# A change to a kernel

A Trainium2 kernel in raw Bass. Each change is traced through the code before it is run; then its result is given, and at the end why.

## The inputs

From the reference program:

~~~python
D_MODEL = 2048
BATCH = 1
SEQ = 256
DEPTH = 1
DEC_BATCH = 8
DEC_SEQ = 4
PAST_LEN = 2048
PAGE_SIZE = 128
N_HEADS = 8
HEAD_DIM = 128
ATTN_WIDTH = N_HEADS * HEAD_DIM
IDX_HEADS = 16
IDX_DIM = 64
TOPK_MAX = 256
CONV_WIDTH = D_MODEL // 2
CONV_K = 3
D_FF = 4 * D_MODEL
N_BUCKETS = 32
MAX_DISTANCE = 128
Q_BLOCK = 64
EPS = 1e-6
SPLITS = (ATTN_WIDTH, ATTN_WIDTH, ATTN_WIDTH,
          IDX_HEADS * IDX_DIM, IDX_DIM, IDX_HEADS,
          CONV_WIDTH, CONV_WIDTH, CONV_WIDTH,
          D_MODEL, D_MODEL)
N_IN = sum(SPLITS)
kernel_name = "hybrid_dsa_shortconv_gated_step"
_drawn_inputs = setup_inputs
def setup_inputs(seed: int = 0) -> dict:
    key = jax.random.key(seed)
    ks = jax.random.split(key, 20)
    n_pages = PAST_LEN // PAGE_SIZE
    n_pool = (DEC_BATCH * n_pages * 5) // 4
    nrm = lambda k, shape, scale: jax.random.normal(k, shape, jnp.float32) * scale
    page_table = jax.random.permutation(ks[0], n_pool)[:DEC_BATCH * n_pages].reshape(DEC_BATCH, n_pages).astype(jnp.int32)
    return {
        "x_prompt": nrm(ks[1], (BATCH, SEQ, D_MODEL), 1.0),
        "x_sample": nrm(ks[2], (DEC_BATCH, DEC_SEQ, D_MODEL), 1.0),
        "cache_k": nrm(ks[3], (DEPTH, n_pool, PAGE_SIZE, N_HEADS, HEAD_DIM), 1.0),
        "cache_v": nrm(ks[4], (DEPTH, n_pool, PAGE_SIZE, N_HEADS, HEAD_DIM), 1.0),
        "cache_kidx": nrm(ks[5], (DEPTH, n_pool, PAGE_SIZE, IDX_DIM), 1.0),
        "state_conv": nrm(ks[6], (DEPTH, DEC_BATCH, CONV_K - 1, CONV_WIDTH), 1.0),
        "page_table": page_table,
        "rel_bias": nrm(ks[7], (N_BUCKETS, N_HEADS), 0.1),
        "norm_mix_g": 1.0 + nrm(ks[8], (DEPTH, D_MODEL), 0.01),
        "w_in": nrm(ks[9], (DEPTH, D_MODEL, N_IN), D_MODEL ** -0.5),
        "conv_w": nrm(ks[10], (DEPTH, CONV_K, CONV_WIDTH), CONV_K ** -0.5),
        "w_pa": nrm(ks[11], (DEPTH, ATTN_WIDTH, D_MODEL), ATTN_WIDTH ** -0.5),
        "w_pb": nrm(ks[12], (DEPTH, CONV_WIDTH, D_MODEL), CONV_WIDTH ** -0.5),
        "w_o": nrm(ks[13], (DEPTH, D_MODEL, D_MODEL), D_MODEL ** -0.5),
        "norm_mlp_g": 1.0 + nrm(ks[14], (DEPTH, D_MODEL), 0.01),
        "w_mlp_in": nrm(ks[15], (DEPTH, D_MODEL, D_FF), D_MODEL ** -0.5),
        "w_mlp_out": nrm(ks[16], (DEPTH, D_FF, D_MODEL), D_FF ** -0.5),
        "norm_final_g": 1.0 + nrm(ks[17], (D_MODEL,), 0.01),
    }
def setup_inputs(seed=0):
    import zlib
    import numpy as np
    out = dict(_drawn_inputs(seed))
    spreads = {}
    factors = {'rel_bias': 42.596,
     'norm_mix_g': 3.937,
     'norm_mlp_g': 37.381,
     'norm_final_g': 31.854,
     'cache_k': 4.249,
     'cache_v': 4.803,
     'cache_kidx': 4.708}
    for name, (base, spread) in spreads.items():
        noise = np.random.default_rng([zlib.crc32(name.encode()), seed]).standard_normal(out[name].shape)
        drawn = base * np.exp(spread * noise) if base else spread * noise
        out[name] = __import__('jax').numpy.asarray(drawn.astype(out[name].dtype))
    for name, factor in factors.items():
        out[name] = (out[name] * factor).astype(out[name].dtype)
    return out
~~~

## The kernel

This version passes the check below. Parts that the changes do not touch are left out, as marked.

~~~python
from contextlib import ExitStack
import concourse.bass as bass
from concourse import mybir
ALU = mybir.AluOpType
ACT = mybir.ActivationFunctionType
F32 = mybir.dt.float32
I32 = mybir.dt.int32
F32R = mybir.dt.float32r
U32 = mybir.dt.uint32
AX_X = mybir.AxisListType.X
P = 128
D = 2048
KT = D // P
SEQ = 256
DB, DT = 8, 4
NS = DB * DT
# ... lines 17 to 19 left out
IH, ID = 16, 64
# ... lines 21 to 23 left out
PAST, PS = 2048, 128
# ... lines 25 to 43 left out
WI0 = KI0 + ID
# ... lines 45 to 48 left out
KW = ID + IH
SEGS = [QI0, Q0, K0, V0, CX0, CC0, CB0]
CONST_P = [("ident", P), ("rs", 4 * P), ("rall", P), ("s32", NS), ("b4", P), ("ok4", 4),
           ("iota", NPG), ("tpos", 1), ("nd", DT), ("lo", NB), ("npos", DT), ("par", 1)]
CONST_E = [("onehot", TW), ("amask", DB * P), ("causal", 3 * P), ("pgsel", P), ("r8", 1)]
KP, VP = 15, 31
# ... lines 55 to 88 left out
def build(nc, I, O):
    with ExitStack() as ctx:
# ... lines 91 to 120 left out
        scw = sb("scw", [P, PAST + 4])
# ... lines 122 to 136 left out
        kiN = sb("kiN", [P, 3, ID])
        sp = sb("sp", [P, 2, H, NS])
        qs2 = sb("qs2", [P, DB, IH, DT])
# ... lines 140 to 146 left out
        rbr = sb("rbr", [P, DT, H])
# ... lines 148 to 169 left out
        sc2 = scw[0:2 * NS, 0:W2]
        vals, pos2 = scw[0:2 * NS, W2 + 2:W2 + 2 + TOPK], scw[0:2 * NS, W2 + 2 + TOPK:W2 + 2 + 2 * TOPK]
        bval, bpos = scw[0:NS, W2 + 2 + 2 * TOPK:W2 + 2 + 3 * TOPK], scw[0:NS, W2 + 2 + 3 * TOPK:W2 + 2 + 4 * TOPK]
        oneb = view(scw, 0, [UNITS, NB])
        eq, eqp = view(scw, 0, [UNITS, NPG]), view(scw, UNITS * NPG, [UNITS, NPG])
        eqn = view(scw, 0, [DT, TOPK], NS)
        pT = scw[:, 768:768 + 3 * P]
        lps = [scw[:, a:a + 3 * P] for a in (1152, 1536)]
        xin, xs = view(kvf, 0, [2, D]), view(uv, 0, [D], NS)
        dg = view(scw, 512, [3, P])
# ... lines 180 to 195 left out
        Amat = view(scw, 1024, [DB, P], 2 * NS)
        Wc = view(zf, 4096, [DB, 2 * NS])
# ... lines 198 to 200 left out
        wiT = scw[0:IH, 0:TOK]
# ... lines 202 to 209 left out
        rl, rln = view(uv, 0, [2, 2, 512]), uv[0:ID, 2048:2048 + NS]
# ... lines 211 to 219 left out
        def const(name, rows=P):
            where, t = (CP, cp) if name in CP else (CE, ce)
            a, n = where[name]
            return t[0:rows, a:a + n]
        PM = ctx.enter_context(nc.psum_tensor("PM", [P, 8, 512], F32))
        S = {n: ctx.enter_context(nc.semaphore(n)) for n in (
            "x_in consts_in early_in wk_in rb_in small_in gains_in state_in qs_copied snew_done snew_relu "
# ... lines 227 to 232 left out
            "pscore_done pscore_relu pscore_acc kp_turned kp_copied sscore_done sscore_relu scomb_done scomb_added "
# ... lines 234 to 267 left out
        def _(eng):
# ... lines 269 to 293 left out
            eng.dma_start(rbr[:].rearrange("p a b -> p (a b)"),
                          I["rel_bias"][0:DT, :].rearrange("(o a) b -> o (a b)", o=1).to_broadcast([P, DT * H])).then_inc(S["small_in"], 16)
            for t in range(DT):
                eng.dma_start(pti[t:NS:DT, :], I["page_table"]).then_inc(S["small_in"], 16)
# ... lines 298 to 326 left out
            for half in range(2):
                c = slice(D // 2 * half, D // 2 * half + D // 2)
                eng.wait_ge(S["yv_ready"], half + 1)
                eng.dma_start(O["y_prompt"][0:P, c], ynat[:, 0, c]).then_inc(S["y_out"], 16)
            for half in range(2):
                c = slice(D // 2 * half, D // 2 * half + D // 2)
                if half == 0:
# ... lines 334 to 339 left out
        def _(pe):
            def bank(i, a=0, n=512, rows=P, r0=0):
                return PM[r0:r0 + rows, i, a:a + n]
# ... lines 343 to 345 left out
            def win_half(p, half, after=None):
                if half == 0 and p >= 2:
                    evac_done(pe, p - 1)
                for j in range(4):
                    low_done(pe, UNIT * p + 4 * half + j)
                    if p == 0:
                        pe.wait_ge(S["gl_ready"], CK * half + 2 * j + 2)
                    elif p == RAW:
                        pe.wait_ge(S["hl_ready"], CK * half + 2 * j + 2)
                    th, tl = (uH, uL) if p < RAW else (hH, hL)
                    for o in range(2):
                        out = bank(2 * (p % 2) + o, 0, TOK)
                        for n in range(2):
                            k = CK * half + 2 * j + n
# ... lines 360 to 442 left out
            def kiwi_turn(j):
                if j == 1:
# ... lines 445 to 447 left out
                    pe.matmul(bank(4, 0, DB), const("pgsel", NPG), ptTf[:], start=True, stop=True).then_inc(S["prow_sum"], 1)
                elif j == 3:
                    pe.wait_ge(S["ident_in"], 16)
                    pe.wait_ge(S["prow_ready"], 1)
                    for i, (a, n) in enumerate(tok_tiles):
                        m = transpose(bank(4, ID * i, ID, n), kiT[0:ID, a:a + n])
                    for i, (a, n) in enumerate(tok_tiles):
                        m = transpose(bank(4, 3 * ID + IH * i, IH, n), wiT[:, a:a + n])
                    m.then_inc(S["win_turned"], 1)
            win_half(2, 0, kiwi_turn)
            win_half(2, 1)
            def bias_table():
                pe.wait_ge(S["rbk_ready"], 1)
                pe.matmul(bank(6, 0, TW), rbw, const("onehot")[0:NB, :],
                          start=True, stop=True).then_inc(S["tab_done"], 1)
            def wc_turn():
                pe.wait_ge(S["amat_ready"], 1)
                for j in range(DB):
                    m = transpose(bank(6, 2 * NS * j, 2 * NS), Amat[:, j, :])
                m.then_inc(S["wc_turned"], 1)
            def prompt_scores(h):
                if h % 4 == 0:
                    pe.wait_ge(S["win_evac"], h // 4 + 1)
                if h == 0:
                    pe.wait_ge(S["kin_copied"], 2)
                    pe.wait_ge(S["wi_copied"], 3)
                    pe.wait_ge(S["hl_ready"], KT)
                else:
                    pe.wait_ge(S["pscore_relu"], h)
                for a, n in ((0, P), (P, SEQ)):
                    for e in range(2):
                        r = ID * e
                        m = pe.matmul(bank(5 - e, a, n), qiT[r:r + ID, h // 2, a % SEQ:a + P], kiT[r:r + ID, 0:n], start=True, stop=True)
                        if a:
                            m.then_inc(S["pscore_done"], 1)
            def scores_at(half):
                def after(j):
                    at = 4 * half + j
                    if at == 7:
                        wc_turn()
                    elif at:
                        prompt_scores(2 * at - 2)
                return after
            win_half(3, 0, scores_at(0))
            win_half(3, 1, scores_at(1))
            def turn_keys(b):
                pe.wait_ge(pages_in[b], 16)
                for c in range(2):
                    at = 2 * b + c
                    if at < 2:
                        pe.wait_ge(S["wc_copied"], 1)
                    else:
                        pe.wait_ge(S["kp_copied"], at - 1)
                    for g in range(4):
                        m = transpose(bank(6 + c, g * P, P), rawk[b][:, 4 * c + g, :])
                    m.then_inc(S["kp_turned"], 1)
            def scores(b):
                pe.wait_ge(S["kp_copied"], 2 * b + 2)
                q = qs2[:, b].rearrange("p h t -> p (h t)")
                for c in range(2):
                    if b:
                        pe.wait_ge(S["sscore_relu"], 2 * b - 1 + c)
                    for e in range(2):
                        r, o = ID * e, ID * (e ^ c)
                        m = pe.matmul(PM[o:o + ID, 4 + c, :], q[r:r + ID, :], kiP[r:r + ID, b % 2, 512 * c:512 * c + 512],
                                      start=True, stop=True)
# ... lines 514 to 521 stand in the diff
                if b + 2 < DB:
                    turn_keys(b + 2)
                if b:
                    combine(b - 1)
            def samples(j):
                if j == 0:
                    prompt_scores(14)
                    turn_keys(1)
                    pe.wait_ge(S["wc_copied"], 1)
                    pe.wait_ge(S["qs_copied"], 4)
                    pe.wait_ge(S["pscore_relu"], IH)
# ... lines 533 to 550 stand in the diff
                    pe.matmul(bank(5, 0, NPG), const("rall", NS), ptf[:], start=True, stop=True).then_inc(S["spread_done"], 1)
            turn_keys(0)
            prompt_scores(12)
# ... lines 554 to 560 stand in the diff
            pe.wait_ge(S["ptw_read"], 1)
            for quad in range(2):
                for i in range(4):
                    m = transpose(bank(4 + quad, i * P, P, NS), qT[:, 4 * quad + i, SEQ:TOK])
                m.then_inc(S["qn_turned"], 1)
            win_half(8, 1)
            pe.wait_ge(S["qn_copied"], 2)
            pe.wait_ge(S["tab_copied"], 1)
            for half in range(2):
                pe.matmul(bank(6 + half), const("rall", NS), qn[:, 512 * half:512 * half + 512],
                          start=True, stop=True).then_inc(S["q_wide"], 1)
            pairs(9, KP - 1)
            def picked(j):
                if j == 0:
                    pe.wait_ge(S["comb_ready"], 1)
                    for s in range(4):
                        m = pe.matmul(bank(4, 0, UNITS), const("rs", NS)[:, s * P:s * P + P], comb[:, 0:UNITS, s],
                                      start=(s == 0), stop=(s == 3))
                    m.then_inc(S["spread_done"], 1)
            win_half(KP - 1, 0, picked if PICK == 0 else None)
            win_half(KP - 1, 1, picked if PICK == 1 else None)
            def oneb_turn(g):
                pe.wait_ge(S["oneb_ready"], g + 1)
                if g >= 2:
                    pe.wait_ge(S["oneb_copied"], g - 1)
                for i in range(4):
                    m = transpose(bank(4 + g % 2, i * P, P), scw[:, (4 * g + i) * P:(4 * g + i) * P + P])
                m.then_inc(S["oneb_turned"], 1)
            win_half(KP, 0)
            win_half(KP, 1)
            oneb_turn(0)
            win_half(KP + 1, 0)
            oneb_turn(1)
            oneb_turn(2)
            win_half(KP + 1, 1)
            oneb_turn(3)
            def bias_at(j):
                if j == 0:
                    pe.wait_ge(S["oneb_copied"], 4)
                    pe.wait_ge(S["rbk_ready"], 5)
                    for s in range(4):
                        m = pe.matmul(bank(4, 0, 1), const("rs", NS)[:, s * P:s * P + P], comb[:, UNITS, s:s + 1],
                                      start=(s == 0), stop=(s == 3))
                    m.then_inc(S["spread_done"], 1)
                for g in range(*((0, 3), (3, 8), (8, 13), (13, 16))[j]):
                    m = pe.matmul(bank(5, 4 * H * g, 4 * H), onebT[:, g * P:g * P + P], rbk[:], start=True, stop=True)
                if j == 3:
                    m.then_inc(S["bias_done"], 1)
            win_half(KP + 2, 0, bias_at)
            def turn_rows(n):
                out = bank(5 - n % 2)
                if n == 0:
                    pe.wait_ge(S["bias_copied"], 1)
                elif n == 1:
                    pe.wait_ge(S["newpos_read"], 1)
                else:
                    pe.wait_ge(S["nat_copied"], n - 1)
                if n < 8:
                    src, q, quad = kT if n < 4 else vT, n % 4 // 2, n % 2
                    pe.wait_ge(S["win_evac"], 12 if n < 4 else 16)
                    for i in range(4):
                        m = transpose(bank(5 - n % 2, i * P, P), src[:, 4 * quad + i, q * P:q * P + P])
                elif n < 12:
                    src, quad = kT if n < 10 else vT, n % 2
# ... lines 625 to 631 left out
            def rows_at(p, half):
                def after(j):
                    n = 4 * (p - KP - 2) + 2 * (half - 1) + j // 2
# ... lines 635 to 638 left out
            for p in range(KP + 3, KP + 6):
                for half in range(2):
                    win_half(p, half, rows_at(p, half))
# ... lines 642 to 645 left out
            for half in range(2):
                for i in range(4):
                    m = transpose(bank(4 + half, i * P, P, 18), ulast[:, 4 * half + i, :])
# ... lines 649 to 674 left out
            def sums(j):
# ... lines 676 to 678 left out
                elif j == 3:
                    pe.wait_ge(S["soft_ready"], 3)
                    pe.matmul(bank(5, 0, H), const("b4"), small[:, 16:16 + H], start=True, stop=True).then_inc(S["soft_turned"], 1)
            win_half(VP - 1, 0, tops)
            win_half(VP - 1, 1, sums)
            def unit_sum(ring, rows, first=False):
                for h in range(H):
                    q, c = NS * (h % 4), h // 4 * HD
                    m = pe.matmul(PM[q:q + NS, 6, c:c + HD], sp[:, ring, h, :], rows[:, h * HD:h * HD + HD],
# ... lines 688 to 694 left out
            def values_at(p, half):
                def after(j):
                    v = UNIT * (p - VP) + 4 * half + j
                    if v == 0:
                        pe.wait_ge(S["sp_ready"], 1)
                        pe.wait_ge(S["vn_in"], 16 * DT)
# ... lines 701 to 739 left out
        def _(act):
            def bank(i, a=0, n=512, rows=P, r0=0):
                return PM[r0:r0 + rows, i, a:a + n]
            def copy(out, in_, **kw):
                return act.activation(out, in_, ACT.Copy, **kw)
# ... lines 745 to 748 left out
            def gain_pair(w):
                act.wait_ge(S["res_add"], w + 1)
                for k in (2 * w, 2 * w + 1):
                    m = copy(XH[:, k, :], xT[:, k, :], scale=gcol[:, KT + k:KT + k + 1])
# ... lines 753 to 759 left out
            def highs(end):
                for u in range(split[0], min(end, C_MIX)):
# ... lines 762 to 764 left out
                    copy(VH[:, u % 4], raw[u // 2 % 4][:, 2 * (u % 2):2 * (u % 2) + 2, :]).then_inc(S["vh_ready"], 1)
                split[0] = max(split[0], min(end, C_MIX))
            def gain_high(k):
                act.wait_ge(xt_in[sum(a <= k for a, _ in XT_PIECES) - 1], 16)
                copy(uH[:, k, :], xT[:, k, :], scale=gcol[:, k:k + 1]).then_inc(S["gh_ready"], 1)
            def high_x(k):
                act.wait_ge(S["hx_ready"], k + 1)
                copy(hH[:, k, :], bank(6 + k % 2, 0, TOK)).then_inc(S["hh_ready"], 1)
# ... lines 773 to 781 left out
            act.wait_ge(S["wk_in"], 16)
            copy(wkh[:], wk).then_inc(S["wkh_ready"], 1)
            act.wait_ge(S["x1_in"], 16)
            act.wait_ge(S["ssq_act"], 1)
            act.activation(sqj[0], xin[:, 1, :], ACT.Square, accum_out=ssq[:, 1:2]).then_inc(S["ssq_act"], 1)
            act.wait_ge(S["ssq_act"], 2)
            act.wait_ge(S["ssq_dve"], 1)
            act.activation(root3, ssq, ACT.Sqrt, bias=eps[:, 0:1], scale=1.0 / D).then_inc(S["rms_ready"], 1)
            highs(2 * UNIT + 3)
            act.wait_ge(S["rwide_done"], 1)
            copy(rinv[:], bank(5, 0, TOK)).then_inc(S["rinv_copied"], 1)
            highs(2 * UNIT + 4)
            wis = float(ID) ** -0.5 * float(IH) ** -0.5
            for k in range(KT):
                high_x(k)
                if k % 2:
                    highs(2 * UNIT + 5 + k // 2)
                if k == 8:
                    act.wait_ge(S["win_turned"], 1)
                    copy(kiN[:, 0:2, :], bank(4, 0, 2 * ID)).then_inc(S["kin_copied"], 1)
                    copy(kiN[0:NS, 2, :], bank(4, 2 * ID, ID, NS)).then_inc(S["kin_copied"], 1)
                    copy(wiN[:, 0:2, :], bank(4, 3 * ID, 2 * IH), scale=wis).then_inc(S["wi_copied"], 1)
                    for r in (0, NS):
                        copy(wiN[r:r + NS, 2, :], bank(4, 3 * ID + 2 * IH, IH, NS), scale=wis).then_inc(S["wi_copied"], 1)
            act.wait_ge(S["kin_copied"], 2)
            act.dma_start(O["kidx_prompt"].rearrange("(q p) d -> p q d", p=P), kiN[:, 0:2, :]).then_inc(S["kept_out"], 16)
            act.dma_start(O["kidx_sample"], kiN[0:NS, 2, :]).then_inc(S["kept_out"], 16)
            def table_out():
                act.wait_ge(S["tab_done"], 1)
                copy(table, bank(6, 0, TW)).then_inc(S["tab_copied"], 1)
                act.wait_ge(S["tab_copied"], 1)
                act.dma_start(scratch.rearrange("h (r a w) -> (h r) a w", r=P // H, w=TW + 1)[:, :, 0:TW],
                              table.unsqueeze(1).to_broadcast([P, H, TW])).then_inc(S["tab_out"], 16)
            def evac(p, out, func=ACT.Copy):
                highs(UNIT * p + 12)
                act.wait_ge(S["chunk_used"], UNIT * p + UNIT)
                act.activation(out, PM[:, 2 * (p % 2):2 * (p % 2) + 2, 0:TOK], func).then_inc(S["win_evac"], 1)
            def prompt_relu(h):
                act.wait_ge(S["pscore_done"], h + 1)
                if h >= 4:
                    act.wait_ge(S["pscore_acc"], h - 3)
                act.activation(rlp[:, h % 4, :], bank(5 - h % 2, 0, 3 * P), ACT.Relu).then_inc(S["pscore_relu"], 1)
            for h in range(12):
                if h % 2 == 0:
                    highs(3 * UNIT + h // 2 + 5)
                prompt_relu(h)
            highs(3 * UNIT + 11)
            act.wait_ge(S["wc_turned"], 1)
            copy(Wc.rearrange("p a b -> p (a b)"), bank(6, 0, 2 * DB * NS)).then_inc(S["wc_copied"], 1)
            act.wait_ge(S["win_evac"], RAW)
            evac(3, qi[3])
            def bias_load():
                act.wait_ge(S["tab_out"], 16)
                act.dma_start(biasW, scratch[:, 0:P * TW].rearrange("h (p w) -> p h w", w=TW)[:, :, P - 1:P - 1 + SEQ]).then_inc(S["bias_in"], 16)
            for h in range(12, IH):
                prompt_relu(h)
            for at in range(2 * DB):
                b, c = at // 2, at % 2
                if at in (2, 4, 6):
                    highs(UNIT * 4 + 4 + at // 2)
                act.wait_ge(S["sscore_done"], at + 1)
                if b >= 2:
                    act.wait_ge(S["scomb_done"], b - 1)
# ... lines 845 to 853 stand in the diff
                    table_out()
            act.wait_ge(S["early_free"], 1)
            highs(UNIT * 8 + 8)
            for quad in range(2):
                act.wait_ge(S["qn_turned"], quad + 1)
                copy(qn[:, 512 * quad:512 * quad + 512], bank(4 + quad, rows=NS)).then_inc(S["qn_copied"], 1)
            for p in range(8, 12):
                evac(p, kT[:, 2 * (p - 8):2 * (p - 8) + 2, :])
                if p == 8:
                    act.wait_ge(S["kp_turned"], 16)
                    bias_load()
            act.wait_ge(S["pscore_acc"], IH)
            def oneb_copy(g):
                act.wait_ge(S["oneb_turned"], g + 1)
                copy(onebT[:, 512 * g:512 * g + 512], bank(4 + g % 2)).then_inc(S["oneb_copied"], 1)
            def rows_copy(n):
                act.wait_ge(S["nat_done"], n + 1)
                if n < 8:
                    out, in_ = (Kn if n < 4 else Vp)[:, n % 4 // 2, 512 * (n % 2):512 * (n % 2) + 512], bank(5 - n % 2)
                elif n < 12:
                    out, in_ = (kn if n < 10 else vn)[:, 512 * (n % 2):512 * (n % 2) + 512], bank(5 - n % 2, rows=NS)
                else:
                    out = us[:, :, :, 0:2]
                    in_ = bank(5 - n % 2, 0, 2 * CT * DB).rearrange("p (i b j) -> p i b j", i=CT, b=DB)
                copy(out, in_).then_inc(S["nat_copied"], 1)
                if n in (3, 7, 9, 11):
                    act.wait_ge(S["nat_copied"], n + 1)
                if n == 3:
                    act.dma_start(O["k_prompt"].rearrange("(q p) d -> p q d", p=P), Kn).then_inc(S["k_vn_out"], 16)
                elif n == 7:
                    act.dma_start(O["v_prompt"].rearrange("(q p) d -> p q d", p=P), Vp).then_inc(S["kept_out"], 16)
                elif n == 9:
                    act.dma_start(O["k_sample"], kn).then_inc(S["kn_out"], 16)
                elif n == 11:
                    act.dma_start(O["v_sample"], vn).then_inc(S["k_vn_out"], 16)
            for p in range(12, 28):
                if p == KP:
                    highs(UNIT * p + 12)
                    oneb_copy(0)
                elif p == KP + 1:
                    highs(UNIT * p + 8)
                    oneb_copy(1)
                    oneb_copy(2)
                    highs(UNIT * p + 12)
                    oneb_copy(3)
                elif p == KP + 2:
                    highs(UNIT * p + 8)
                    act.wait_ge(S["bias_done"], 1)
                    copy(lgb.rearrange("p u h -> p (u h)"), bank(5)).then_inc(S["bias_copied"], 1)
                    act.dma_start(stN, I["state_conv"]).then_inc(S["state_in"], 16)
                for c in range(UNIT):
                    n = 4 * (p - KP - 2) + (c - 4) // 2
                    if c % 2 and 0 <= n < 13:
                        highs(UNIT * p + c + 5)
                        rows_copy(n)
                if p == 24:
                    act.wait_ge(S["k_vn_out"], 32)
                elif p == 26:
                    highs(UNIT * p + 8)
                    for half in range(2):
                        act.wait_ge(S["ul_turned"], half + 1)
                        copy(uN[:, 512 * half:512 * half + 512], bank(4 + half, rows=18)).then_inc(S["ul_copied"], 1)
                    act.wait_ge(S["ul_copied"], 2)
# ... lines 917 to 925 left out
                if p in (KP + 5, KP + 6):
                    name, rows = ("k_sample", knrep) if p == KP + 5 else ("v_sample", vnrep)
# ... lines 928 to 931 left out
                    for t in range(DT):
                        act.dma_start(rows[t:P:DT, :], O[name].rearrange("(b t) w -> t b w", t=DT)[t].unsqueeze(1).to_broadcast([DB, DT, AW])
                                      ).then_inc(S["kn_in" if p == KP + 5 else "vn_in"], 16)
            def prompt_turned(h):
# ... lines 936 to 938 left out
                copy(pT[:], bank(5, 0, 3 * P)).then_inc(S["pt_copied"], 1)
            def prompt_copied(h):
                act.wait_ge(S["po_done"], h + 1)
                copy(zB[:, h, 0:SEQ], bank(7, 0, SEQ)).then_inc(S["po_copied"], 1)
# ... lines 943 to 957 left out
            for p in range(VP, AP0 + H + 1):
                h = p - AP0
                if p == VP + UNITS // UNIT:
                    highs(UNIT * p + 5)
                    act.wait_ge(S["unit_summed"], UNITS + 1)
                    copy(osb, bank(6, 0, 2 * P)).then_inc(S["o_copied"], 1)
# ... lines 964 to 978 left out
                if p == VP + UNITS // UNIT:
                    act.wait_ge(S["ot_done"], 1)
                    copy(zB[:, 0:H, SEQ:TOK], bank(6, 0, H * NS).rearrange("p (h n) -> p h n", h=H)).then_inc(S["ot_copied"], 1)
# ... lines 982 to 989 left out
            def high(c):
# ... lines 991 to 993 left out
                copy(WH[:, n % 2], wring[:, n % 2]).then_inc(S["wh_ready"], 1)
            def squares(w):
# ... lines 996 to 999 left out
                for n, (at, a, rows) in enumerate(((b, 0, P), (b, 2 * P, P), (b + 1, 0, NS))):
                    m = act.activation(sqy[0:rows, 3 * (w % 2) + n, :], bank(at, a, 2 * P, rows), ACT.Square, accum_out=ssy[0:rows, n, w:w + 1])
# ... lines 1002 to 1006 left out
            for i in range(4):
                act.wait_ge(S["chunk_used"], C_MIX - 3 + i)
                copy(WH[:, 0, 2 * i:2 * i + 2, :], wring[:, 0, 2 * i:2 * i + 2, :]).then_inc(S["wh_piece" if i < 3 else "wh_ready"], 1)
            gate(43)
            next_high(C_MIX + 1)
            for n in range(8):
# ... lines 1013 to 1015 left out
                copy(YH[:, 2 * n:2 * n + 2, :], GA[:, 2 * n:2 * n + 2, :]).then_inc(S["yh_ready"], 1)
# ... lines 1017 to 1041 left out
            for half in range(2):
                c = slice(D // 2 * half, D // 2 * half + D // 2)
                copy(ynat[:, 1, c], ynat[:, 1, c], scale=root3[:, 1:2]).then_inc(S["ya_ready"], 1)
                act.wait_ge(S["ya_ready"], half + 1)
# ... lines 1046 to 1048 left out
        def _(dve):
            step = Chain(dve, S["dve_step"])
            def bank(i, a=0, n=512, rows=P, r0=0):
                return PM[r0:r0 + rows, i, a:a + n]
# ... lines 1053 to 1086 left out
            for q in range(3):
                m = dve.tensor_scalar(dg[:, q, :], const("ident"), root3[:, q:q + 1], None, ALU.mult)
            m.then_inc(S["diag_ready"], 1)
            def evac_raw(p):
                dve.wait_ge(S["chunk_used"], UNIT * p + UNIT)
                dve.tensor_tensor(qi[p], PM[:, 2 * (p % 2):2 * (p % 2) + 2, 0:TOK],
# ... lines 1093 to 1104 left out
            for k in range(KT):
# ... lines 1106 to 1109 left out
                if k == 1:
                    dve.wait_ge(S["kiwi_done"], 1)
                    for r in (0, ID):
                        dve.tensor_tensor(kiT[r:r + ID, :], bank(4, 0, TOK, ID), rinv[0:ID, :], ALU.mult).then_inc(S["kiwi_copied"], 1)
                    dve.tensor_tensor(wiT, bank(4, 0, TOK, IH, ID), rinv[ID:ID + IH, :], ALU.mult).then_inc(S["kiwi_copied"], 1)
                elif k == 3:
                    dve.wait_ge(S["early_in"], 16)
                    dve.wait_ge(S["prow_sum"], 1)
                    dve.tensor_scalar(prow[:], bank(4, 0, DB), 8.0, const("r8")[:, 0:1], ALU.mult, ALU.add).then_inc(S["prow_ready"], 1)
            dve.wait_ge(S["wi_copied"], 3)
            dve.tensor_tensor(Amat.rearrange("p j (b h t) -> p (j b) h t", b=2, h=IH),
                              const("amask", 2 * NS).rearrange("p (n h t) -> p n h t", h=IH, t=DT),
                              wiN[0:2 * NS, 2, :].unsqueeze(1).unsqueeze(3).to_broadcast([2 * NS, 2 * DB, IH, DT]),
# ... lines 1123 to 1135 left out
                    m = dve.scalar_tensor_tensor(out=XL[:, k, :], in0=xT[:, k, :], scalar=gcol[:, KT + k:KT + k + 1],
                                                 in1=XH[:, k, :], op0=ALU.mult, op1=ALU.subtract)
                m.then_inc(S["xl_ready"], 1)
            dve.wait_ge(S["small_in"], 16 * (DT + 2))
            dve.tensor_copy(ptf[:], pti[:]).then_inc(S["ptf_ready"], 1)
            def query(p):
                dve.wait_ge(S["win_evac"], p + 1)
                by = qs2[:].rearrange("p b (j e) t -> p e j b t", e=2)
                for half in range(2):
                    for e in range(2):
                        m = dve.tensor_copy(by[ID * half:ID * half + ID, e, 2 * p:2 * p + 2],
                                            qiT[ID * e:ID * e + ID, 2 * p:2 * p + 2, SEQ:TOK].rearrange("p j (b t) -> p j b t", b=DB))
                m.then_inc(S["qs_copied"], 1)
            def prompt_sum(h):
                dve.wait_ge(S["pscore_relu"], h + 1)
                if h:
                    dve.wait_ge(S["pscore_acc"], h)
                for q, (a, b) in enumerate(((0, P), (P, 3 * P))):
                    m = dve.scalar_tensor_tensor(out=mask2[:, a:b], in0=rlp[:, h % 4, a:b], scalar=wiN[:, q, h:h + 1],
                                                 in1=mask2[:, a:b], op0=ALU.mult, op1=ALU.add)
                m.then_inc(S["pscore_acc"], 1)
            def keys(b):
                for c in range(2):
                    dve.wait_ge(S["kp_turned"], 2 * b + c + 1)
                    if b >= 2:
                        dve.wait_ge(S["sscore_done"], 2 * (b - 1))
                    dve.tensor_copy(kiP[:, b % 2, :].rearrange("x (p j) -> x p j", j=8)[:, :, 4 * c:4 * c + 4],
                                    bank(6 + c).rearrange("x (j p) -> x p j", j=4)).then_inc(S["kp_copied"], 1)
            for h in range(2):
                prompt_sum(h)
            query(0)
            for h in range(2, 6):
                prompt_sum(h)
            query(1)
            for h in range(6, 8):
                prompt_sum(h)
            query(2)
            for h in range(8, 12):
                prompt_sum(h)
            query(3)
            keys(0)
            for h in range(12, IH):
                prompt_sum(h)
            keys(1)
            keys(2)
            dve.wait_ge(S["pscore_acc"], IH)
            step(dve.tensor_scalar(lps[0][:], const("causal"), -1.0, -NEG, ALU.add, ALU.mult))
            step(dve.tensor_scalar(later[:], const("causal")[:, 0:P], -1.0, -OFF, ALU.add, ALU.mult))
            step(dve.tensor_tensor(mask2[:], mask2[:], const("causal"), ALU.mult))
            dve.tensor_tensor(mask2[:], mask2[:], lps[0][:], ALU.add).then_inc(S["early_free"], 1)
            for b in range(3, DB):
                keys(b)
            dve.wait_ge(S["consts_in"], 16)
            dve.wait_ge(S["rb_in"], 16)
            dve.tensor_copy(rbw.rearrange("n (h r) -> n h r", h=H), rb[:].unsqueeze(2).to_broadcast([NB, H, P // H])).then_inc(S["rbk_ready"], 1)
            step(dve.memset(rbk[:], 0.0))
            step(dve.memset(rbs[0:1, :], 0.0))
            step(dve.tensor_tensor(rbs[:], rb[0:NB, :], rbs[:], ALU.subtract))
            for i in range(4):
                dve.tensor_copy(rbk[NB * i:NB * i + NB, H * i:H * i + H], rbs[:]).then_inc(S["rbk_ready"], 1)
            rnew = lg[:, UNITS, :]
            step(dve.tensor_scalar(rnew, rbr[:, 0, :], const("nd")[:, 0:1], None, ALU.mult))
            for b in range(1, DT):
# ... lines 1199 to 1212 stand in the diff
            dve.wait_ge(S["spread_done"], 1)
            dve.tensor_tensor(ptw[:], bank(5, 0, NPG), const("iota"), ALU.subtract).then_inc(S["ptw_read"], 1)
            for i in range(TOPK // 8):
                v8 = vals[:, 8 * i:8 * i + 8]
                step(dve.max(v8, sc2))
                step(dve.max_index(ix[:, 8 * i:8 * i + 8], v8, sc2))
                if i + 1 < TOPK // 8:
                    step(dve.match_replace(sc2, v8, sc2, MARK))
            step(dve.tensor_copy(pos2, ix[:]))
            step(dve.tensor_scalar(pos2, pos2, 2.0, const("par", 2 * NS)[:, 0:1], ALU.mult, ALU.add))
            aval, apos = vals[0:NS, :], pos2[0:NS, :]
            dve.wait_ge(S["qn_copied"], 2)
            bval, bpos, same, apart = (bank(5 - i // 2, TOPK * (i % 2), TOPK, NS) for i in range(4))
            gt, first = scw[0:NS, 0:TOPK], scw[0:NS, TOPK:2 * TOPK]
            dve.tensor_copy(bval, vals[NS:2 * NS, ::-1])
            step(dve.tensor_copy(bpos, pos2[NS:2 * NS, ::-1]))
            dve.tensor_tensor(same, aval, bval, ALU.is_equal)
            dve.tensor_tensor(gt, aval, bval, ALU.is_gt)
            step(dve.tensor_tensor(first, apos, bpos, ALU.is_lt))
            dve.tensor_tensor(apart, apos, bpos, ALU.subtract)
            step(dve.tensor_tensor(same, same, first, ALU.mult))
            step(dve.tensor_tensor(gt, gt, same, ALU.add))
            step(dve.tensor_tensor(first, apart, gt, ALU.mult))
            pos = comb[:, 0:UNITS, :].rearrange("p u s -> p (u s)")
            dve.tensor_tensor(pos, bpos, first, ALU.add).then_inc(S["comb_ready"], 1)
            def prompt_top(i):
                for a, b in ((0, P), (P, 3 * P)):
                    step(dve.max(m8p[:], mask2[:, a:b]))
                    step(dve.match_replace(mask2[:, a:b], m8p[:], mask2[:, a:b], MARK))
            for i in range(2):
                prompt_top(i)
            dve.wait_ge(S["spread_done"], 2)
            pw = bank(4, 0, UNITS)
            row = small[:, 0:UNITS]
            dve.tensor_scalar(row, pw, float(PAST - 1), None, ALU.min)
            step(dve.tensor_scalar(pgi[:], pw, float(PAST - 1), None, ALU.min))
            step(dve.tensor_scalar(pgi[:], pgi[:], 7, None, ALU.logical_shift_right))
            step(dve.tensor_tensor(eq, pgi[:].unsqueeze(2).to_broadcast([P, UNITS, NPG]),
                                   const("iota").unsqueeze(1).to_broadcast([P, UNITS, NPG]), ALU.is_equal))
            step(dve.tensor_tensor(eqp, eq, ptw[:].unsqueeze(1).to_broadcast([P, UNITS, NPG]), ALU.mult))
            step(dve.tensor_reduce(dist[:], eqp, AX_X, ALU.add))
            step(dve.scalar_tensor_tensor(out=row, in0=dist[:], scalar=float(PS), in1=row, op0=ALU.mult, op1=ALU.add))
            dve.tensor_copy(offs[:], row).then_inc(S["rows_ready"], 1)
            lows(UNIT * KP + 5)
            step(dve.tensor_scalar(dist[:], pw, -1.0, const("tpos")[:, 0:1], ALU.mult, ALU.add))
            dve.wait_ge(S["rows_ready"], 1)
            step(dve.tensor_scalar(row, pw, PAST - 0.5, OFF, ALU.is_gt, ALU.mult))
            step(dve.tensor_tensor(eqn, pos.unsqueeze(1).to_broadcast([NS, DT, TOPK]),
                                   const("npos", NS).unsqueeze(2).to_broadcast([NS, DT, TOPK]), ALU.is_equal))
            step(dve.tensor_reduce(comb[:, UNITS, :], eqn, AX_X, ALU.max))
            def one_hot(g):
                u = slice(UNITS // 4 * g, UNITS // 4 * g + UNITS // 4)
                dve.tensor_tensor(oneb[:, u, :], dist[:, u].unsqueeze(2).to_broadcast([P, UNITS // 4, NB]),
                                  const("lo").unsqueeze(1).to_broadcast([P, UNITS // 4, NB]), ALU.is_ge).then_inc(S["oneb_ready"], 1)
            def by_query(rows):
                by2 = rows.rearrange("p (a b) -> p a b", a=2)
                step(dve.tensor_tensor(by2, by2, PM[:, 6:8, :], ALU.mult))
            def by_head(rows, out):
                dve.tensor_reduce(out, rows.rearrange("p (h d) -> p h d", h=H), AX_X, ALU.add).then_inc(S["unit_read"], 1)
            dve.wait_ge(S["q_wide"], 2)
            cx = zB[:, CT:KT, :]
            def gated(p):
                i, b = 2 * (p - 20), 2 * (p % 2)
# ... lines 1276 to 1279 left out
                dve.tensor_tensor(up[:, i:i + 2, 2:SEQ + 2], PM[:, b:b + 2, 0:SEQ], cx[:, i:i + 2, 0:SEQ], ALU.mult)
                dve.tensor_tensor(us[:, i:i + 2, :, 2:6], PM[:, b:b + 2, SEQ:TOK].rearrange("p i (b t) -> p i b t", b=DB),
                                  cx[:, i:i + 2, SEQ:TOK].rearrange("p i (b t) -> p i b t", b=DB), ALU.mult).then_inc(S["cc_evac"], 1)
            turn = 20
            for n in range(UNITS):
# ... lines 1285 to 1295 left out
                elif n == NEWKEY:
                    dve.wait_ge(S["kn_in"], 16 * DT)
# ... lines 1298 to 1331 left out
            def spread(ring, col):
                dve.tensor_tensor(sp[:, ring], const("s32").unsqueeze(1).to_broadcast([P, H, NS]), col, ALU.mult).then_inc(S["sp_ready"], 1)
# ... lines 1334 to 1356 left out
            def conv_samples():
                x = cx[:, :, SEQ:TOK].rearrange("p i (b t) -> p i b t", b=DB)
                part = view(scw, 0, [CT, DB, DT])
                for j in range(3):
                    w = gcol[:, 3 * KT + CT * j:3 * KT + CT * j + CT].unsqueeze(2).unsqueeze(3).to_broadcast([P, CT, DB, DT])
                    step(dve.tensor_tensor(part if j else x, us[:, :, :, j:j + DT], w, ALU.mult))
# ... lines 1363 to 1426 left out
            with dve.Fori(0, 4) as t:
                step.enter(t, 2)
                for n in range(2):
                    ga, gb = (g[:, bass.ds(t * 4 + 2 * n, 2), :] for g in (GA, GB))
                    dve.wait_ge(S["chunk_used"], t * 4 + (C_MIX + 2 * n + 1))
                    dve.tensor_tensor(gb, gb, PM[:, 4 * n:4 * n + 2, 0:TOK], ALU.mult)
                    low(0, t * 4 + (2 * n + 3))
                    dve.wait_ge(S["chunk_used"], t * 4 + (C_MIX + 2 * n + 2))
                    step(dve.tensor_tensor(ga, ga, PM[:, 4 * n + 2:4 * n + 4, 0:TOK], ALU.mult))
# ... lines 1436 to 1445 left out
            def residual_pair(base, t, i, ahead=True, y=None):
# ... lines 1447 to 1452 left out
                dve.tensor_tensor(x2, x2, PM[:, 2 * i:2 * i + 2, 0:TOK], ALU.add).then_inc(S["res_add"], 1)
                if ahead:
                    low(1, t * 4 + (base - C_MIX + 2 * i + 4))
            def y_out(w):
                dve.wait_ge(S["y_squared"], w + 1)
                b, c = 4 + 2 * (w % 2), slice(2 * P * w, 2 * P * w + 2 * P)
# ... lines 1459 to 1462 left out
            for w in range(8):
# ... lines 1464 to 1468 left out
                dve.tensor_tensor(x2, x2, PM[:, 2 * (w % 2):2 * (w % 2) + 2, 0:TOK], ALU.add).then_inc(S["res_add"], 1)
                low(1, 2 * w + (C_WO - C_MIX + 4))
            gain_low(7)
            for f in range(DFF // D):
                base = C_MLP + 32 * f
                def relu_pair(t, i, root=False):
# ... lines 1475 to 1478 left out
                    dve.scalar_tensor_tensor(out=tr[:, i], in0=PM[:, 2 * i:2 * i + 2, 0:TOK], scalar=0.0,
# ... lines 1480 to 1514 left out
            for half in range(2):
                c = slice(D // 2 * half, D // 2 * half + D // 2)
                dve.tensor_scalar(ynat[:, 0, c], ynat[:, 0, c], root3[:, 0:1], None, ALU.mult).then_inc(S["yv_ready"], 1)
            c = slice(D // 2, D)
            dve.tensor_scalar(ysam[0:NS, c], ysam[0:NS, c], root3[0:NS, 2:3], None, ALU.mult).then_inc(S["yv_ready"], 1)
        @block.gpsimd
        def _(pool):
# ... lines 1522 to 1575 left out
            c = slice(0, D // 2)
            pool.tensor_scalar(ysam[0:NS, c], ysam[0:NS, c], root3[0:NS, 2:3], None, ALU.mult).then_inc(S["yp_ready"], 1)
def constants():
# ... lines 1579 to 1592 left out
    c["ok4"] = ok
    c["iota"] = np.broadcast_to(np.arange(NPG), (P, NPG))
    c["lo"] = np.broadcast_to(np.array(BUCKET_LO), (P, NB))
    c["npos"] = np.broadcast_to(PAST + np.arange(DT), (P, DT))
    c["par"] = (p // NS % 2)[:, None]
    c["tpos"] = (PAST + (p // 4) % 4)[:, None]
    c["nd"] = (np.maximum((p // 4) % 4 - p % 4, 0)[:, None] == np.arange(DT)[None, :])
# ... lines 1600 to 1606 left out
    am = np.zeros((P, DB, 2, IH, DT))
    for e in range(2):
        for b in range(DB):
            for t in range(DT):
                am[NS * e + DT * b + t, b, e, :, t] = 1
# ... lines 1612 to 1620 left out
_SHAPES = {"x_prompt": (SEQ, D), "x_sample": (NS, D), "cache_k": (POOL * PS, AW), "cache_v": (POOL * PS, AW),
           "cache_kidx": (POOL * 8, PS // 8 * ID), "state_conv": (DB * 2, CW), "page_table": (DB, NPG), "rel_bias": (NB, H),
# ... lines 1623 to 1625 left out
_OUTS = [("y_prompt", (SEQ, D), (1, SEQ, D)), ("y_sample", (NS, D), (DB, DT, D)),
         ("k_prompt", (SEQ, AW), (1, 1, SEQ, H, HD)), ("v_prompt", (SEQ, AW), (1, 1, SEQ, H, HD)),
         ("kidx_prompt", (SEQ, ID), (1, 1, SEQ, ID)), ("conv_prompt", (2, CW), (1, 1, 2, CW)),
         ("k_sample", (NS, AW), (1, DB, DT, H, HD)), ("v_sample", (NS, AW), (1, DB, DT, H, HD)),
         ("kidx_sample", (NS, ID), (1, DB, DT, ID)), ("conv_sample", (DB * 2, CW), (1, DB, 2, CW))]
def in_tiles(w):
    rows, cols = w.shape
    kt = min(rows // P, KT)
    t = w.reshape(rows // (kt * P), kt, P, cols // CN, CN).transpose(0, 3, 2, 1, 4)
# ... lines 1635 to 1640 left out
    arrays, I = {}, {}
# ... lines 1642 to 1654 left out
        I[name] = nc.dram_tensor(name, a.shape, mybir.dt.from_np(a.dtype), kind="ExternalInput").ap()
# ... lines 1656 to 1659 left out
~~~

## The check

Each version is built for the chip and then run in the instruction-level simulator with its race detector on. The run must end, and the outputs must be finite and agree with the reference within bounds. A version can fail by a data race, a semaphore race, a deadlock, NaN or inf, wrong values, a read of memory that it has not written, or a refusal by the build. The simulator fills memory that was never written with NaN and refuses most reads of bytes that still belong to an earlier tile.

## Change 1, to the kernel above

~~~diff
--- before.py
+++ after.py
@@ -514,8 +514,15 @@
                     m.then_inc(S["sscore_done"], 1)
             def combine(b):
                 pe.wait_ge(S["sscore_relu"], 2 * b + 2)
-                for c in range(2):
-                    m = pe.matmul(PM[ID * c:ID * c + ID, 2 + c, :], Wc[:, b, :], rl[:, b % 2, c, :], start=(b == 0), stop=(b == DB - 1))
+                if b == 0:
+                    pe.wait_ge(S["snew_relu"], 1)
+                for x in range(2):
+                    r = slice(ID * x, ID * x + ID)
+                    for c in range(2):
+                        for half in range(2):
+                            g = NS * (2 * c + half)
+                            m = pe.matmul(PM[g:g + NS, 2 + x, 0:256], Wc[r, b, NS * x:NS * x + NS], rl[r, b % 2, c, 256 * half:256 * half + 256],
+                                          start=(b == 0), stop=(b == DB - 1))
                 m.then_inc(S["scomb_done"], 1)
             def ask(b):
                 scores(b)
@@ -533,18 +540,18 @@
                 elif j == 1:
                     ask(0)
                     for i in range(DB):
-                        m = pe.matmul(bank(3, DT * i, DT, ID), qs2[0:ID, i].rearrange("p h t -> p (h t)"),
+                        m = pe.matmul(bank(3, 256 + DT * i, DT, ID), qs2[0:ID, i].rearrange("p h t -> p (h t)"),
                                       kiT[0:ID, SEQ + DT * i:SEQ + DT * i + DT], start=True, stop=True)
                     m.then_inc(S["snew_done"], 1)
                 elif j == 2:
                     for b in range(1, DB):
                         ask(b)
+                else:
+                    combine(DB - 1)
                     pe.wait_ge(S["snew_relu"], 1)
                     for i in range(DB):
-                        m = pe.matmul(bank(3, ID, DT, NS), Wc[0:ID, i, 0:NS], rln[:, DT * i:DT * i + DT], start=(i == 0), stop=(i == DB - 1))
+                        m = pe.matmul(bank(4, 0, DT, NS), Wc[0:ID, i, 0:NS], rln[:, DT * i:DT * i + DT], start=(i == 0), stop=(i == DB - 1))
                     m.then_inc(S["snew_done"], 1)
-                else:
-                    combine(DB - 1)
                     pe.wait_ge(S["consts_in"], 16)
                     pe.wait_ge(S["ptf_ready"], 1)
                     pe.wait_ge(S["kp_copied"], 2 * DB)
@@ -554,7 +561,7 @@
             win_half(4, 0, samples)
             win_half(4, 1)
             bias_table()
-            pe.wait_ge(S["scomb_added"], 4)
+            pe.wait_ge(S["scomb_added"], 9)
             pairs(5, 8)
             win_half(8, 0)
             pe.wait_ge(S["win_evac"], 8)
@@ -845,9 +852,11 @@
                 act.activation(rl[:, b % 2, c, :], bank(4 + c), ACT.Relu).then_inc(S["sscore_relu"], 1)
                 if at == 1:
                     act.wait_ge(S["snew_done"], 1)
-                    act.activation(rln, bank(3, 0, NS, ID), ACT.Relu).then_inc(S["snew_relu"], 1)
+                    act.activation(rln, bank(3, 256, NS, ID), ACT.Relu).then_inc(S["snew_relu"], 1)
             act.wait_ge(S["scomb_done"], DB)
-            copy(sc2[:, 0:512], bank(2, rows=2 * NS)).then_inc(S["scomb_added"], 1)
+            for x in range(2):
+                for half in range(2):
+                    copy(sc2[NS * x:NS * x + NS, 256 * half:256 * half + 256], bank(2 + x, 0, 256, NS, NS * half)).then_inc(S["scomb_added"], 1)
             for p in range(4, 8):
                 evac(p, qT[:, 2 * (p - 4):2 * (p - 4) + 2, :])
                 if p == 4:
@@ -1199,14 +1208,15 @@
                 step(dve.scalar_tensor_tensor(out=rnew, in0=rbr[:, b, :], scalar=const("nd")[:, b:b + 1],
                                               in1=rnew, op0=ALU.mult, op1=ALU.add))
             dve.wait_ge(S["scomb_done"], DB)
-            for i in range(2):
-                dve.tensor_copy(scw[NS * (1 - i):NS * (1 - i) + NS, 512:1024],
-                                PM[ID + NS * i:ID + NS * i + NS, 3, :]).then_inc(S["scomb_added"], 1)
+            for x in range(2):
+                for half in range(2):
+                    dve.tensor_copy(scw[NS * (1 - x):NS * (1 - x) + NS, 512 + 256 * half:768 + 256 * half],
+                                    bank(2 + x, 0, 256, NS, ID + NS * half)).then_inc(S["scomb_added"], 1)
             snew, srow = small[0:NS, 0:DT], small[0:NS, 8:8 + DT]
             dve.wait_ge(S["snew_done"], 2)
             step(dve.tensor_scalar(srow, const("ok4", NS), -1.0, -NEG, ALU.add, ALU.mult))
-            dve.tensor_tensor(snew, bank(3, ID, DT, NS), const("ok4", NS), ALU.mult).then_inc(S["scomb_added"], 1)
-            dve.wait_ge(S["scomb_added"], 4)
+            dve.tensor_tensor(snew, bank(4, 0, DT, NS), const("ok4", NS), ALU.mult).then_inc(S["scomb_added"], 1)
+            dve.wait_ge(S["scomb_added"], 9)
             step(dve.tensor_tensor(snew, snew, srow, ALU.add))
             for e in range(2):
                 step(dve.tensor_copy(scw[NS * e:NS * e + NS, W2 - 2:W2], snew.rearrange("n (i e) -> n i e", e=2)[:, :, e]))
~~~

### Trace

1. The diff, hunk by hunk.
- `combine(b)`: two 128-row matmuls become eight, each `PM[g:g + NS, 2 + x, 0:256]`, contraction rows `r` of 64 partitions; new wait `snew_relu >= 1` at b = 0.
- `samples` j = 1: the new-key scores move to bank 3, columns 256 and up.
- `samples` j = 2/3: the `rln` sum moves from bank 3 (j = 2) to bank 4 (j = 3, after `combine(DB - 1)`).
- PE: `scomb_added` wait 4 → 9.
- ACT: `rln` reads bank 3, columns 256:288; one copy of bank 2 becomes four copies from banks 2 and 3, partitions 0:64.
- DVE: two copies of bank 3 become four from banks 2 and 3, partitions 64:128; `snew` reads bank 4; wait 4 → 9.

2. What `rl` and `Wc` hold. `scores` writes `PM[o:o + ID, 4 + c, :]` with `o = ID * (e ^ c)`. For c = 0, rows 0:64 hold parity e = 0 and rows 64:128 parity 1; for c = 1 they are swapped. `am[NS * e + DT * b + t, b, e, :, t] = 1`, so after the transpose `Wc[p, b, n]` is non-zero only where p's half equals n's half (p // 64 = n // 32). `Wc[:, b, :]` is block diagonal: rows 0:64 with columns 0:32, rows 64:128 with columns 32:64.

3. Does the new `combine` compute the same sums? `Wc[r, b, NS * x:NS * x + NS]` is diagonal block x, 64 × 32; the dropped blocks are zeros. `rl[r, b % 2, c, 256 * half:...]` is 64 × 256 on the same partitions. Output: bank 2 + x, partitions g = 0, 32, 64, 96 for (c, half) = (0,0), (0,1), (1,0), (1,1). Its parity is x ^ c, its keys 512c + 256·half onward.

4. Accumulation bits. The Trainium skill, "PSUM — Partial Sum Buffer", states that a first matmul clears written-bits over its bank on the quadrants it writes, and that different row tiles may not write one bank at once. At b = 0 the eight matmuls take eight distinct bank × quadrant pairs, so no `start` clears another group. b = 1…7 accumulate, b = 7 stops. Row tile 0:64 goes only to bank 2, row tile 64:128 only to bank 3. No other PE write touches bank 3 between b = 0 and b = 7: the new-key matmuls are at j = 1, before `combine(0)` inside `ask(1)`, and the `rln` sum has left bank 3. The groups stay intact.

5. New-key scores in bank 3. i = 0 writes columns 256:260, i = 7 columns 284:288, partitions 0:64; ACT reads 256:288, partitions 0:64, after `snew_done >= 1`. Could `combine(0)` write bank 3, quadrants 0–1, during that read? `if b == 0: pe.wait_ge(S["snew_relu"], 1)` holds it. The row tiles differ (0:64, then 64:128), and the same wait separates them. Deadlock? ACT at at = 1 needs `sscore_done >= 2` and `snew_done >= 1`, both raised at j = 1. PE is not waiting on anything later.

6. The `rln` sum in bank 4, partitions 0:32, columns 0:4. The last reader of bank 4 is ACT's relu at at = 14, which brings `sscore_relu` to 15. `combine(7)` waits `sscore_relu >= 16` earlier on PE. Its rows 0:64 differ from the last `combine` matmuls' rows 64:128, but the banks are 4 and 3. DVE reads it after `snew_done >= 2`. The next PE write of bank 4 (`qn` transposes) stands after `scomb_added >= 9`. `win_half(4, 1)` writes banks 0–1, `bias_table` bank 6, the spread matmul bank 5. Ordered on both sides.

7. Copy placement. Old ACT: `sc2[0:32, 0:512]` parity 0, `sc2[32:64, 0:512]` parity 1. New: x = 0, half = 1 copies bank 2, partitions 32:64 to `sc2[0:32, 256:512]`, which is c = 0, parity 0, keys 256:512. Old DVE, i = 0: PM[64:96, 3] (c = 1, block 0, parity 1) to rows 32:64. New, x = 0: bank 2, partitions 64 + 32·half to rows 32:64, columns 512 + 256·half; x = 1: bank 3 to rows 0:32. Both mappings agree, and all 64 × 1024 elements are written once. Start partitions are 0, 32, 64, 96 with 32 rows, one fp32 PSUM input each; a 96 → 0 move already existed at old i = 1.

8. `scomb_added` count. Old: ACT 1 + DVE 2 + 1 = 4. New: ACT 4 + DVE 4 + 1 = 9. Both waits are at the full total, so only all nine increments meet them. PE's `pairs(5, 8)` reuses banks 2–3 after that wait. ACT's copies need only `scomb_done >= 8`, and its `evac(4)` follows them, so no cycle forms through PE's wait.

9. ACT and DVE now read the same banks. Both wait `scomb_done >= 8` and nothing orders them against each other. Before, ACT read bank 2 only and DVE bank 3 only. Now ACT reads banks 2 and 3 on partitions 0:32 and 32:64; DVE reads banks 2 and 3 on partitions 64:96 and 96:128. Is that a bank conflict? The Trainium skill, "PSUM — Partial Sum Buffer", states that two engines collide on one bank × quadrant, reads against reads included, and that the same pairs on different quadrants of one bank ran clean when measured. ACT holds quadrants 0–1, DVE quadrants 2–3, by `NS * half` against `ID + NS * half`. They are disjoint. The SBUF destinations are disjoint too: columns 0:512 against 512:1024.

10. Neighbouring instructions and moved waits. The eight PE matmuls increment `scomb_done` on the last; the Trainium skill, "TensorE: Matmul & The Clock Gate", states that matmuls complete in program order and that tile positions sit at 0/32/64/96. ACT's four copies and DVE's four copies write disjoint regions, and DVE's later reads of `sc2` follow its wait for 9. The `snew_relu` wait removed from j = 2 reappears at j = 3. `rl` reuse still rests on `scomb_done >= b - 1`. Earlier contents of `scw` columns 0:1024 meet the same waits as before. DVE's read of bank 4 against ACT's relu of bank 4 is ordered through `sscore_relu` → PE → `snew_done >= 2`. The DVE 2-SBUF-input quadrant rule does not arise, since `snew` takes one PSUM input.

11. Weighing. Values, counts and accumulation groups agree, and no fault was followed to a failure. The riskiest new access is the unordered pair of ACT and DVE reads in banks 2 and 3; it is closed by the partition offsets `NS * half` and `ID + NS * half`, which keep the engines in separate quadrants. A detector that judged by whole bank would report a conflict there, which is the main remaining risk. The version is expected to pass.

Verdict before the run: it passes the check (chance of passing: 77 in 100).

### Result

The version passed the check.

## Why change 1 passed

A near version failed with a data race:

~~~text
PsumBankConflict: PSUM bank conflict (core 0): PE WRITE(PM) and the earlier Activation READ(PM) both use PSUM bank 3, partitions 0-31, and nothing orders them: the earlier instruction is Activation instruction #109 and engine PE is only synchronized with Activation instructions through #108.
Prior Instruction I-11971 : ACT Activation wait:S[snew_done]>=1 out=[dt.float32@uv_56_set+2048:[[2448, 64], [1, 32]]] in=[dt.float32@PM_set+1792:[[4096, 64], [1, 32]], 0, 1, 0] func=ActivationFunctionType.Relu  update:S[snew_relu]++1
[cut]
~~~

From that version to this one:

~~~diff
--- before.py
+++ after.py
@@ -515,4 +515,6 @@
             def combine(b):
                 pe.wait_ge(S["sscore_relu"], 2 * b + 2)
+                if b == 0:
+                    pe.wait_ge(S["snew_relu"], 1)
                 for x in range(2):
                     r = slice(ID * x, ID * x + ID)
@@ -549,5 +551,5 @@
                     pe.wait_ge(S["snew_relu"], 1)
                     for i in range(DB):
-                        m = pe.matmul(bank(3, 320, DT, NS), Wc[0:ID, i, 0:NS], rln[:, DT * i:DT * i + DT], start=(i == 0), stop=(i == DB - 1))
+                        m = pe.matmul(bank(4, 0, DT, NS), Wc[0:ID, i, 0:NS], rln[:, DT * i:DT * i + DT], start=(i == 0), stop=(i == DB - 1))
                     m.then_inc(S["snew_done"], 1)
                     pe.wait_ge(S["consts_in"], 16)
@@ -1214,5 +1216,5 @@
             dve.wait_ge(S["snew_done"], 2)
             step(dve.tensor_scalar(srow, const("ok4", NS), -1.0, -NEG, ALU.add, ALU.mult))
-            dve.tensor_tensor(snew, bank(3, 320, DT, NS), const("ok4", NS), ALU.mult).then_inc(S["scomb_added"], 1)
+            dve.tensor_tensor(snew, bank(4, 0, DT, NS), const("ok4", NS), ALU.mult).then_inc(S["scomb_added"], 1)
             dve.wait_ge(S["scomb_added"], 9)
             step(dve.tensor_tensor(snew, snew, srow, ALU.add))
~~~

The weakest place is bank 3. The change makes `combine(0)` write `PM[g:g + NS, 2 + x, 0:256]` on all four quadrants of bank 3, while ACT's `act.activation(rln, bank(3, 256, NS, ID), ACT.Relu)` reads partitions 0:64 of that bank. The columns differ (0:256 against 256:288), but the Trainium skill, "PSUM — Partial Sum Buffer", states that two engines on one bank × quadrant collide even at disjoint columns, with error status 1004 and mostly wrong data.

The existing wait `sscore_relu >= 2 * b + 2` is 2 at b = 0. It is met by the relu at `at == 1`, which stands just before the `rln` read on ACT. The added `if b == 0: pe.wait_ge(S["snew_relu"], 1)` covers that read.

The near version lacked it. Its message names the `snew_relu` Relu as Activation #109, with PE synchronized only through #108, on bank 3, partitions 0-31. The PE write is not named in the printed part, but the code fixes it: the first PE write to bank 3, partitions 0:32, after that read is the x = 1, g = 0 matmul of `combine(0)`. The other difference, the `rln` sum moved from `bank(3, 320, DT, NS)` to `bank(4, 0, DT, NS)`, is not the reported fault, since that matmul follows `pe.wait_ge(S["snew_relu"], 1)` in both versions.

In the kernel before the change the full-width bank 3 write went to partitions 64:128, other quadrants than the read, which kept them apart. The pass settles nothing about the chip; the disjoint-quadrant ACT and DVE reads rest on the same skill rule there.

The trace in hindsight. The forecast was right. Step 5 decided it: it set `combine(0)` against ACT's read of bank 3 and closed it with the `snew_relu` wait, the line the near version lacked. Step 11 ranked the ACT and DVE reads as riskiest; the near run points to the access of step 5 instead. The pass settles the doubt about a whole-bank detector for the simulator only. Step 6 rested on left-out definitions (`pairs`, the `samples` callback order), and step 10's claim on earlier `scw` contents rested on unchanged waits without tracing them.

To carry over. When a matmul's output is re-tiled onto more quadrants of a PSUM bank, list every other engine's read or write of that bank × quadrant, even at other columns. Check that the PE wait covers that very read, for example by its own increment, by one on a later compute instruction of the same engine or through a chain of waits over another engine, and not just the instruction before it.
